# A change to a kernel

A Trainium2 kernel in Tile for eight cores. Each change is traced through the code before it is run; then its result is given, and at the end why.

## The inputs

From the reference program:

~~~python
D_MODEL = 1024
BATCH = 1
SEQ = 512
DEPTH = 2
CHUNK = 64
MIX_WIDTH = D_MODEL
SSM_WIDTH = MIX_WIDTH // 2
SSM_GROUP_CH = 16
SSM_GROUPS = SSM_WIDTH // SSM_GROUP_CH
SSM_STATE = 64
DT_MIN = 1e-3
DT_MAX = 1e-1
ATTN_WIDTH = MIX_WIDTH - SSM_WIDTH
HEAD_DIM = 64
N_HEADS = ATTN_WIDTH // HEAD_DIM
Q_BLOCK = 128
IN_WIDTH = SSM_WIDTH + 3 * ATTN_WIDTH + N_HEADS
PEER_HEADS = 8
PEER_N_KEYS = 128
PEER_EXPERTS = PEER_N_KEYS * PEER_N_KEYS
PEER_TOPK = 16
PEER_QUERY_DIM = 128
PEER_HALF = PEER_QUERY_DIM // 2
PEER_BLOCK = 128
RMS_EPS = 1e-6
kernel_name = "hybrid_s5_fox_peer_trunk"
~~~

The reference program's inputs, by name, type and shape, before any split over the cores:

~~~text
x: bfloat16 [1, 512, 1024]
norm1_g: bfloat16 [2, 1024]
w_in: bfloat16 [2, 1024, 2056]
ssm_lambda_re: bfloat16 [2, 32, 64]
ssm_lambda_im: bfloat16 [2, 32, 64]
ssm_log_dt: bfloat16 [2, 32]
ssm_b_re: bfloat16 [2, 32, 64, 16]
ssm_b_im: bfloat16 [2, 32, 64, 16]
ssm_c_re: bfloat16 [2, 32, 16, 64]
ssm_c_im: bfloat16 [2, 32, 16, 64]
ssm_d: bfloat16 [2, 32, 16]
ssm_w_glu: bfloat16 [2, 512, 512]
ssm_b_glu: bfloat16 [2, 512]
fox_b_f: bfloat16 [2, 8]
g_ssm_out: bfloat16 [2, 512]
g_attn_out: bfloat16 [2, 512]
w_o: bfloat16 [2, 1024, 1024]
norm2_g: bfloat16 [2, 1024]
peer_w_q: bfloat16 [2, 1024, 1024]
peer_keys: bfloat16 [2, 8, 2, 128, 64]
peer_u: bfloat16 [2, 16384, 1024]
peer_v: bfloat16 [2, 16384, 1024]
norm_f: bfloat16 [1024]
~~~

## The kernel

This version passes the check below. Parts that the changes do not touch are left out, as marked.

~~~python
import math
import concourse.bass as bass
from concourse import mybir
F32 = mybir.dt.float32
BF = mybir.dt.bfloat16
U32 = mybir.dt.uint32
ALU = mybir.AluOpType
ACTF = mybir.ActivationFunctionType
AX = mybir.AxisListType
RG = [list(range(8))]
EPS = 1e-6
NEG = -1e30
# ... lines 13 to 29 left out
def kernel(tc, ins, outs):
# ... lines 31 to 33 left out
    clk = dict(PE=0.0, ACT=0.0, DVE=0.0, POOL=0.0, SP=0.0, DMA=0.0)
    W, R, EV = {}, {}, {}
# ... lines 36 to 41 left out
    def free(ap):
        n = 1
        for d in ap.shape[1:]:
            n *= d
        return n
    def note(eng, outs, inns, cost, lat=0.12):
        t = clk[eng]
# ... lines 49 to 58 left out
        clk[eng] = t
# ... lines 60 to 65 left out
    class Eng:
        def __init__(self, e, name):
            self.e, self.n = e, name
        def __getattr__(self, op):
# ... lines 70 to 72 left out
            def g(*a, **k):
# ... lines 74 to 78 left out
                if self.n == "PE":
                    mv = k["rhs"] if op == "matmul" else inns[0]
                    c = free(k["rhs"]) if op == "matmul" else mv.shape[0]
# ... lines 82 to 98 left out
                return f(*a, **k)
            return g
    V, S, G, T = Eng(nc.vector, "DVE"), Eng(nc.scalar, "ACT"), Eng(nc.gpsimd, "POOL"), Eng(nc.tensor, "PE")
    def dma(out_, in_, q="SP"):
        n = free(out_) * out_.shape[0] * 2
        t = clk[q] = clk[q] + 0.5
        for v in (W.get(nm(out_)), R.get(nm(out_))):
            if v:
# ... lines 107 to 113 stand in the diff
    def sig(name, *deps):
        EV[name] = max([now[0]] + [W[nm(x)][0] for x in deps])
    def ready(need):
        t = 0.0
        for x in need or ():
            if isinstance(x, str):
                if x not in EV:
                    return None
# ... lines 122 to 125 left out
    def run(gens):
        st = [[g, None] for g in gens]
        while st:
# ... lines 129 to 140 left out
            now[0] = max(now[0], clk["PE"])
    with ExitStack() as es:
        const = es.enter_context(tc.sbuf_pool(name="const", bufs=1))
        wts = es.enter_context(tc.sbuf_pool(name="wts", bufs=1, reuse_waits="tile"))
        ssm = es.enter_context(tc.sbuf_pool(name="ssm", bufs=1))
        big = es.enter_context(tc.sbuf_pool(name="big", bufs=1, reuse_waits="tile"))
        work = es.enter_context(tc.sbuf_pool(name="work", bufs=1, reuse_waits="tile"))
        two = es.enter_context(tc.sbuf_pool(name="two", bufs=2, reuse_waits="tile"))
        uv_ = es.enter_context(tc.sbuf_pool(name="uv", bufs=16, reuse_waits="tile"))
        pmm = es.enter_context(tc.psum_pool(name="pmm", bufs=4))
        ppo = es.enter_context(tc.psum_pool(name="ppo", bufs=2))
        ptr = es.enter_context(tc.psum_pool(name="ptr", bufs=1))
        def mm_t(name="mm"):
            return pmm.tile([128, 512], F32, tag="mm", name=name)
        def mmb_t(name="mmb"):
            return pmm.tile([128, 1024], BF, tag="mm", name=name)
# ... lines 157 to 162 left out
        def gather(dst, src, pat, kind="rearrange"):
# ... lines 164 to 171 left out
            for d in dst:
                clk["DMA"] = max(clk["DMA"], t + 1.0) + free(d[:]) * d[:].shape[0] * (4 if d[:].dtype == F32 else 2) / 350e3
            for x in dst:
                W[nm(x)] = (clk["DMA"] + 1.2, "DMA")
            for x in src:
                R[nm(x)] = (clk["DMA"], "DMA")
# ... lines 178 to 186 left out
        pre = preS.enter_context(tc.sbuf_pool(name="pre", bufs=1, reuse_waits="tile"))
# ... lines 188 to 191 left out
        G.memset(wraw[:, :, 65:66], 0.0)
# ... lines 193 to 196 left out
        G.memset(identf[:], 1.0)
        G.affine_select(identf[:], identf[:], pattern=[[-1, 128]], compare_op=ALU.is_equal, fill=0.0, base=0, channel_multiplier=1)
# ... lines 199 to 201 left out
        G.memset(neghalf[:], -0.5)
        sg = const.tile([128, 1], F32, name="sg")
        G.memset(sg[0:64, :], 1.0)
        G.memset(sg[64:128, :], -1.0)
        ix = const.tile([128, 81], F32, name="ix")
        kw = dict(channel_multiplier=0, allow_small_or_imprecise_dtypes=True)
        G.iota(ix[:, 0:9], pattern=[[1, 9]], base=0, **kw)
        G.iota(ix[:, 9:17], pattern=[[-1, 8]], base=7, **kw)
        G.iota(ix[:, 17:81], pattern=[[1, 64]], base=0, **kw)
        iota_n = const.tile([128, 128], BF, name="iota_n")
        G.iota(iota_n[:], pattern=[[1, 128]], base=0, **kw)
        cmask = const.tile([128, 128], F32, name="cmask")
        G.memset(cmask[:], 0.0)
        G.affine_select(cmask[:], cmask[:], pattern=[[-1, 128]], compare_op=ALU.is_ge, fill=NEG, base=0, channel_multiplier=1)
        ones_c = const.tile([128, 1], F32, name="ones_c")
        G.memset(ones_c[:], 1.0)
        ones_b = const.tile([1, 128], BF, name="ones_b")
        G.memset(ones_b[:], 1.0)
        id2 = const.tile([64, 16], BF, name="id2")
        G.memset(id2[:], 0.0)
        selb = const.tile([128, 2, 32], BF, name="selb")
        G.memset(selb[:], 0.0)
        sel1 = const.tile([128, 16], F32, name="sel1")
        wpl = const.tile([128, 4, 240], BF, name="wpl")
        G.memset(wpl[:], 0.0)
# ... lines 227 to 231 left out
        MT = ssm.tile([128, 8, 128], F32, name="MT")
        Q1 = ssm.tile([128, 8, 8, 16], F32, name="Q1")
        Q2 = ssm.tile([128, 8, 8, 16], F32, name="Q2")
        WT = ssm.tile([128, 8, 128], F32, name="WT")
        WT2 = ssm.tile([128, 8, 128], F32, name="WT2")
        lam = pre.tile([8, 2, 128], BF, name="lam")
        for c_, nm_ in enumerate(("ssm_lambda_re", "ssm_lambda_im")):
            dma(lam[:, c_, 0:64], ins[nm_].rearrange("l g p -> (l g) p"), "ACT")
        ldt = pre.tile([128, 8], BF, name="ldt")
        dma(ldt[:], ins["ssm_log_dt"][:].rearrange("l g -> (l g)").unsqueeze(0).to_broadcast([128, 8]), "ACT")
        dd = pre.tile([8, 16], BF, name="dd")
        dma(dd[:], ins["ssm_d"][:].rearrange("l g h -> (l g) h"), "ACT")
# ... lines 244 to 248 left out
        for t_, a, b in ((X1b, "ssm_b_re", "ssm_b_im"), (X2b, "ssm_b_im", "ssm_b_re")):
            dma(t_[0:64], ins[a].rearrange("l g p h -> p (l g) h"), "POOL")
            dma(t_[64:128], ins[b].rearrange("l g p h -> p (l g) h"), "POOL")
# ... lines 252 to 260 left out
        for H in range(2):
            xb = work.tile([32, 1024], BF, tag=("th", "ysb")[H], name="xb")
            dma(xb[:], ins["x"][0, bass.ds(pid * 32 + 256 * H, 32), :])
            xbs.append(xb)
        def rstd_of(ssq, P, n, scale, name):
            t = two.tile([128, 4], F32, tag="rs", bufs=6, name=name)
            V.tensor_scalar(t[0:P, 0:n], ssq, scale, EPS, op0=ALU.mult, op1=ALU.add)
            r = two.tile([128, 4], F32, tag="rs", bufs=6, name=name + "r")
            G.tensor_tensor(r[0:P, 0:n], t[0:P, 0:n], neghalf[0:P, 0:n], op=ALU.pow)
            return r
        def sumsq(src, n, acc=None):
            P = src.shape[0]
            junk = work.tile([128, 1024], BF, tag="junk", name="junk")
            if acc is None:
                acc = two.tile([32, 1], F32, tag="ssq", bufs=6, name="ssq")[:]
            S.activation(junk[0:P, 0:n], src, ACTF.Square, accum_out=acc)
            return acc
        def trans8(src, gcol, hi, lo):
# ... lines 279 to 282 left out
            gb = gains[:, gcol : gcol + 8].unsqueeze(2).to_broadcast([128, 8, 32])
            if lo is None:
                V.tensor_tensor(hi, pv3, gb, op=ALU.mult)
                return
            t = work.tile([128, 8, 32], F32, tag="trt", name="trt")
            V.tensor_tensor(t[:], pv3, gb, op=ALU.mult)
            S.copy(hi, t[:])
            V.tensor_tensor(lo, t[:], hi, op=ALU.subtract)
# ... lines 291 to 298 stand in the diff
            for c_ in range(2):
                T.transpose(pp[:, 8 * c_ : 8 * c_ + 8], lam[:, c_, :], identb[0:8, 0:8])
            T.transpose(pp[:, 16:24], dd8[:].rearrange("n s h -> n (s h)"), identb[0:8, 0:8])
            lrli = pre.tile([128, 24], F32, name="lrli")
            V.tensor_copy(lrli[:], pp[:, 0:24])
            lr, li = lrli[:, 0:8], lrli[:, 8:16]
            lrd = pre.tile([128, 8], F32, name="lrd")
            V.tensor_tensor(lrd[:], lr, dt[:], op=ALU.mult)
# ... lines 307 to 309 left out
            def frac(dst, src, shape, t):
                V.tensor_scalar(t, src, MAGIC, MAGIC, op0=ALU.add, op1=ALU.subtract)
                V.tensor_tensor(dst, src, t, op=ALU.subtract)
# ... lines 313 to 318 left out
            def outer(dst, vec, lo, hi):
                n = hi - lo
                V.tensor_tensor(dst, vec.unsqueeze(2).to_broadcast([128, 8, n]), ix[:, lo:hi].unsqueeze(1).to_broadcast([128, 8, n]), op=ALU.mult)
            mag = pre.tile([128, 8, 17], F32, name="mag")
            outer(mag[:], lrd[:], 0, 17)
            S.activation(mag[:], mag[:], ACTF.Exp)
            outer(ang[:, 0, :, 0:17], tu[:], 0, 17)
            outer(ang[:, 0, :, 17:81], t8[:], 17, 81)
            fr3 = work.tile([128, 8, 81], F32, tag="fw", name="fr3")
# ... lines 328 to 330 left out
            S.activation(ang[:], ang[:], ACTF.Sin, scale=TWO_PI_LO)
            shared.update(lrli=lrli, mag=mag, ang=ang)
        def ssm_prep(l):
            ls = slice(4 * l, 4 * l + 4)
            lrli, mag, ang = shared["lrli"], shared["mag"][:, ls, :], shared["ang"][:, :, ls, :]
            lr, li, dcol = lrli[:, 4 * l : 4 * l + 4], lrli[:, 8 + 4 * l : 12 + 4 * l], lrli[:, 16:24]
            def pt_(shape, name):
                return pre.tile(shape, F32, tag=name, name=name)
            if l == 0:
                G.tensor_copy(CN[:, :, 1, 1, :], CN[:, :, 0, 0, :])
                G.tensor_copy(CN[:, :, 1, 0, :], CN[:, :, 0, 1, :])
# ... lines 342 to 345 left out
            CT1x = pt_([128, 4, 64], "CT1x")
            G.memset(CT1x[:], 0.0)
            CT2 = pt_([128, 4, 16], "CT2")
# ... lines 349 to 351 left out
            V.tensor_copy(CT2[:], pc[:, 64:128].rearrange("p (g h) -> p g h", h=16))
            CT1 = CT1x[:, :, 0:16]
            Pi = pt_([128, 4, 17], "Pi")
            Pr = pt_([128, 4, 17], "Pr")
            sPi = pt_([128, 4, 17], "sPi")
            yield [CT2]
            V.tensor_tensor(Pi[:], mag, ang[:, 0, :, 0:17], op=ALU.mult)
            V.tensor_tensor(Pr[:], mag, ang[:, 1, :, 0:17], op=ALU.mult)
            V.tensor_scalar(sPi[:], Pi[:], sg[:, 0:1], None, op0=ALU.mult)
            yield [sPi]
            sc = pt_([128, 8, 4], "sc")
            nr, den, q0, q1, zr, zi, szi, rden = [sc[:, k_, :] for k_ in range(8)]
            ar, ai = Pr[:, :, 1], Pi[:, :, 1]
# ... lines 365 to 368 left out
            yield [sc]
            V.tensor_scalar(nr, ar, 1.0, None, op0=ALU.subtract)
# ... lines 371 to 374 left out
            yield [sc]
            V.tensor_tensor(q0, ai, lr, op=ALU.mult)
            V.tensor_tensor(q1, nr, li, op=ALU.mult)
            V.tensor_tensor(zi, q0, q1, op=ALU.subtract)
            V.tensor_tensor(zi, zi, rden, op=ALU.mult)
            V.tensor_scalar(szi, zi, sg[:, 0:1], None, op0=ALU.mult)
            zrb, szb = zr.unsqueeze(2).to_broadcast([128, 4, 16]), szi.unsqueeze(2).to_broadcast([128, 4, 16])
            Bb1 = pt_([128, 4, 16], "Bb1")
            Bb2 = pt_([128, 4, 16], "Bb2")
            tb = pt_([128, 4, 16], "tb")
            X1, X2 = X1b[:, ls, :], X2b[:, ls, :]
            V.tensor_tensor(Bb1[:], X1, zrb, op=ALU.mult)
            V.tensor_tensor(tb[:], X2, szb, op=ALU.mult)
            V.tensor_tensor(Bb1[:], Bb1[:], tb[:], op=ALU.subtract)
# ... lines 389 to 393 left out
            Vp = pt_([128, 4, 15, 16], "Vp")
            G.memset(Vp[:, :, 8:15, :], 0.0)
            tq = work.tile([128, 4, 8, 16], F32, tag="fw", name="tq")
            SH = [128, 4, 8, 16]
            def pw(t, lo):
                return t[:, :, lo : lo + 8].unsqueeze(3).to_broadcast(SH)
            def hb(t):
                return t.unsqueeze(2).to_broadcast(SH)
# ... lines 402 to 407 stand in the diff
                T.transpose(pw_[:, 128 * g : 128 * g + 128], Vp[:, g, 0:8, :].rearrange("p e h -> p (e h)"), identf[:])
            pwv = pw_[:].rearrange("p (g a q) -> p g a q", g=4, a=2)
            S.copy(WT[:, ls, :], pw_[:].rearrange("p (g q) -> p g q", g=4))
            w2 = WT2[:, ls, :].rearrange("p g (a q) -> p g a q", a=2)
            S.copy(w2[:, :, 0, :], pwv[:, :, 1, :])
            S.activation(w2[:, :, 1, :], pwv[:, :, 0, :], ACTF.Copy, scale=-1.0)
            V.tensor_copy(SIN[:, ls, :], ang[:, 0, :, 17:81])
            V.tensor_copy(COS[:, ls, :], ang[:, 1, :, 17:81])
            V.tensor_copy(DEC[:, ls], mag[:, :, 8])
            khl = pre.tile([64, 4, 240], BF, tag="khl", name="khl")
            for gp_ in range(2):
# ... lines 419 to 423 left out
                S.copy(kv, pk[0:64, 0:480])
                V.tensor_tensor(kv[32:64], pk[32:64, 0:480], kv[32:64], op=ALU.subtract)
            yield [khl]
            pm = mm_t("pmT")
            for g in range(4):
                for s in range(8):
                    T.matmul(pm[:, 128 * g + 16 * s : 128 * g + 16 * s + 16], lhsT=khl[:, g, 16 * (7 - s) : 16 * (15 - s)], rhs=id2[:], start=True, stop=True)
            for g in range(4):
# ... lines 432 to 447 stand in the diff
        for H in range(2):
            hs.append(big.tile([32, 1024], F32, tag="h", bufs=2, name="h"))
        def start():
            ssq = const.tile([128, 4], F32, name="ssq4")
            xT = [big.tile([128, 8, 256], BF, tag="xall", bufs=2, name="xT") for H in range(2)]
            L[0]["x"] = xT
            yield [grow]
            gp = tr_t(BF)
            T.transpose(gp[:, 0:16], grow[:], identb[0:16, 0:16])
            V.tensor_copy(gains[:, 0:16], gp[:, 0:16])
            for t in range(4):
                sumsq(xnat[:, t, :], 1024, ssq[:, t : t + 1])
# ... lines 460 to 466 stand in the diff
            V.tensor_copy(rbc[:], r4[:])
            yield [wraw]
# ... lines 469 to 475 stand in the diff
            yield [rbc]
            prb = mm_t("prb")
            for t in range(4):
                T.matmul(prb[:, 128 * t : 128 * t + 128], lhsT=rbc[:, t : t + 1].to_broadcast([128, 128]), rhs=identf[:], start=True, stop=True)
            S.copy(RB, prb[:])
            sig("x0", whi)
        def small():
# ... lines 483 to 487 left out
            for H in range(2):
                G.tensor_copy(hs[H][:], xbs[H][:])
# ... lines 490 to 493 left out
            gp = tr_t(BF)
            T.transpose(gp[:, 0:32], grow2[:], identb[0:32, 0:32])
            V.tensor_copy(gains[:, 16:48], gp[:, 0:32])
        def loads(l):
            d = L[l]
            if l == 1:
                yield "proj0_1"
# ... lines 501 to 507 stand in the diff
            dma(d["bglu"][:], ins["ssm_b_glu"][l].unsqueeze(0))
            sig("wglu%d" % l, d["wglu"], d["bglu"])
            kn = two.tile([128, 8, 2, 64], BF, tag="ur", name="kn")
            dma(kn[:], ins["peer_keys"][l].rearrange("h a n d -> n h a d"))
            kbd = wts.tile([128, 8, 2, 128], BF, tag="kbd", name="kbd")
            d["kbd"] = kbd
            G.memset(kbd[:], 0.0)
# ... lines 515 to 520 left out
            S.copy(kbd[64:128, :, 1, :], pkv[64:128])
# ... lines 522 to 526 left out
            sig("wo%d" % l, d["wo"])
# ... lines 528 to 533 left out
            sig("loads%d" % l, d["wq"])
        def utrans(l):
            d = L[l]
            d["UT"] = []
            for e in range(16):
                if l == 1:
                    yield "v0_3_%d" % (e // 2)
                    ur = two.tile([128, 1024], BF, tag="ur", name="ur")
# ... lines 542 to 544 left out
                else:
                    EV["u0e%d" % e] = W["u0_%d" % e][0]
                    yield "u0e%d" % e
                    urv = ubuf[:, e % 8, :]
                pu = ut_t() if e % 2 == 0 else mmb_t("utr")
                for k in range(8):
                    T.transpose(pu[:, 128 * k : 128 * k + 128], urv[:, 128 * k : 128 * k + 128], identb[:])
                if l == 0 and e < 8:
# ... lines 553 to 560 stand in the diff
            sig("ut%d" % l)
        def norm1(l, H):
            d = L[l]
            yield "h%d_%d" % (l, H)
            h = hs[H]
            r = rstd_of(sumsq(h[:], 1024), 32, 1, 1.0 / 1024, "r1")
            yield [r]
            xn = work.tile([32, 1024], F32, tag="fw", name="xn")
# ... lines 569 to 571 left out
            xa = big.tile([128, 8, 8, 32], BF, tag="xall", bufs=2, name="xa")
            gather([xa], [xh], ["R p k t -> S p R k t"], "repeat")
            d.setdefault("x", []).append(xa)
            sig("x%d_%d" % (l, H), xa)
        def mixer(l, H):
            d = L[l]
# ... lines 578 to 581 left out
            if H == 1:
                yield "mix%d_0" % l
            W = d["w"]
            nA = len(W)
# ... lines 586 to 589 left out
            if H == 0:
# ... lines 591 to 593 left out
                G.memset(d["vaug"][:, :, 64:65], 1.0)
            kaug, vaug, Zall = d["kaug"], d["vaug"], d["Zall"]
            def proj(dst, c0, c1):
                i = 0
                for k in range(8):
                    for a in range(nA):
                        T.matmul(dst, lhsT=W[a][:, k, c0:c1], rhs=xm(k), start=(i == 0), stop=(i == 8 * nA - 1))
                        i += 1
            def scaled(dst, src, P0, P1, eng=None):
                if l == 0:
                    V.tensor_tensor(dst, src, RB[P0:P1, c_], op=ALU.mult)
                else:
                    S.copy(dst, src)
            pkf = mm_t("pkf")
            proj(pkf[0:65, 0:256], 0, 65)
            fw = work.tile([128, 4, 256], F32, tag="fw", name="fw")
            fa, fm, fr_ = [fw[64:65, q_, :] for q_ in range(3)]
# ... lines 611 to 614 left out
            S.preload_act_table_set("natural_log_exp_and_others")
            S.activation(fa, fsrc, ACTF.Abs, bias=fbf[64:65, l : l + 1])
            V.tensor_scalar(fm, fsrc, fbf[64:65, l : l + 1], 0.0, op0=ALU.add, op1=ALU.min)
            S.activation(fa, fa, ACTF.Exp, scale=-1.0)
            S.activation(fa, fa, ACTF.Ln, bias=1.0)
            scaled(kaug[0:64, c_], pkf[0:64, 0:256], 0, 64)
            V.tensor_tensor(fa, fa, fm, op=ALU.subtract)
            init = 0.0 if H == 0 else kaug[64:65, 255:256]
            V.tensor_tensor_scan(kaug[64:65, c_], ones_c[64:65, 0:1].to_broadcast([1, 256]), fa, init, op0=ALU.mult, op1=ALU.add)
# ... lines 624 to 626 left out
            qaug = work.tile([65, 256], F32, tag="qaug", name="qaug")
            G.memset(qaug[64:65, :], 8.0)
# ... lines 629 to 632 left out
            G.tensor_copy(uhl[0:64, :], utf[:])
            V.tensor_tensor(uhl[64:128, :], utf[:], uhl[0:64, :], op=ALU.subtract)
# ... lines 635 to 639 left out
            sig("proj%d_%d" % (l, H))
# ... lines 641 to 647 left out
            S.copy(Uc[:].rearrange("p g c -> p (g c)"), pu_[:, 0:128])
# ... lines 649 to 653 left out
            S.copy(va[:, :, 0:64], pvv)
            V.tensor_tensor(va[:, :, 65:129], pvv, va[:, :, 0:64], op=ALU.subtract)
            yield [kaug, qaug]
            Ps = []
            for jj in range(2):
# ... lines 659 to 662 left out
                mx = two.tile([128, 1], F32, tag="mx", name="mx")
                V.tensor_reduce(mx[:], ps[:, 0:n], axis=AX.X, op=ALU.max)
                nb = two.tile([128, 1], F32, tag="nb", name="nb")
                V.tensor_scalar(nb[:], mx[:], -0.125, None, op0=ALU.mult)
                P = two.tile([128, 512], BF, tag="P", name="P")
                S.activation(P[:, 0:n], ps[:, 0:n], ACTF.Exp, bias=nb[:, 0:1], scale=0.125)
# ... lines 669 to 678 left out
            ls = slice(4 * l, 4 * l + 4)
            pxv = px[:, 0:256].rearrange("p (a g c) -> p a g c", a=2, g=4)
            V.tensor_tensor(Z[:], pxv[:, 0], COS[:, ls, cs], op=ALU.mult)
            V.tensor_tensor(Z2[:], pxv[:, 1], SIN[:, ls, cs], op=ALU.mult)
            V.tensor_tensor(Z[:], Z[:], Z2[:], op=ALU.add)
            for g in range(4):
                n = 4 * l + g
                init = 0.0 if H == 0 else Zall[:, g, 31:32]
                V.tensor_tensor_scan(Zall[:, g, cs], DEC[:, n : n + 1].to_broadcast([128, 32]), Z[:, g, :], init, op0=ALU.mult, op1=ALU.add)
            ZC = work.tile([128, 4, 32], F32, tag="ZC", name="ZC")
            ZS = work.tile([128, 4, 32], F32, tag="ZS", name="ZS")
            if H == 0:
                G.memset(ZC[:, :, 0:1], 0.0)
                G.memset(ZS[:, :, 0:1], 0.0)
            o0 = 1 - H
            a0, a1 = (0, 31) if H == 0 else (31, 63)
            V.tensor_tensor(ZC[:, :, o0:32], Zall[:, :, a0:a1], COS[:, ls, a0:a1], op=ALU.mult)
            V.tensor_tensor(ZS[:, :, o0:32], Zall[:, :, a0:a1], SIN[:, ls, a0:a1], op=ALU.mult)
            yield Ps
            PT = work.tile([128, 4, 256], BF, tag="PT", name="PT")
            for jj in range(2):
                j = 2 * H + jj
                pt = tr_t(BF)
# ... lines 702 to 708 stand in the diff
                o_ = py[0:32, 128 * g : 128 * g + 128]
                T.matmul(o_, lhsT=Uc[:, g, :], rhs=MT[:, n, :], start=True, stop=False)
                T.matmul(o_, lhsT=ZC[:, g, :], rhs=Q1[:, n].rearrange("p s h -> p (s h)"), start=False, stop=False)
                T.matmul(o_, lhsT=ZS[:, g, :], rhs=Q2[:, n].rearrange("p s h -> p (s h)"), start=False, stop=True)
            ysb = work.tile([32, 8, 64], F32, tag="ysb", name="ysb")
            S.activation(ysb[:].rearrange("p s (g h) -> p g s h", g=4), py[0:32, :].rearrange("p (g s h) -> p g s h", g=4, s=8), ACTF.Gelu_apprx_tanh)
            yield [PT]
            att = work.tile([32, 8, 64], F32, tag="att", name="att")
            for jj in range(2):
# ... lines 718 to 725 left out
                rz = two.tile([32, 4, 1], F32, tag="rz", name="rz")
                V.reciprocal(rz[:], pov[:, :, 64:65])
                V.tensor_tensor(att[:, 4 * jj : 4 * jj + 4, :], pov[:, :, 0:64], rz[:].to_broadcast([32, 4, 64]), op=ALU.mult)
            ain = work.tile([32, 8, 64], F32, tag="ain", name="ain")
            sin_ = work.tile([32, 8, 64], F32, tag="sin", name="sin")
            gather([sin_, ain], [ysb, att], ["R (S q) s f -> S (q s) R f", "R t S f -> S t R f"])
            d["in%d" % H] = (sin_, ain)
            sig("mix%d_%d" % (l, H))
            sig("a2a%d_%d" % (l, H), ain, sin_)
        def token(l, H):
            d = L[l]
            hl = l == 0
            yield "a2a%d_%d" % (l, H)
            if H == 1:
                yield "tok%d_0" % l
            h = hs[H]
            sin_, ain = d["in%d" % H]
            gv = sin_[:].rearrange("p R f -> p (R f)")
            av = ain[:].rearrange("p R f -> p (R f)")
            pg = tr_t(F32)
            for k in range(4):
                T.transpose(pg[:, 32 * k : 32 * k + 32], gv[:, 128 * k : 128 * k + 128], identf[0:32, 0:32])
            ghl = work.tile([128, 2, 128], BF, tag="ghl", name="ghl")
# ... lines 749 to 754 stand in the diff
            nA = 2 if hl else 1
            for k in range(4):
                for a in range(nA):
                    T.matmul(pz[0:32, :], lhsT=ghl[:, a, 32 * k : 32 * k + 32], rhs=d["wglu"][:, k, :], start=False, stop=(k == 3 and a == nA - 1))
# ... lines 759 to 768 stand in the diff
            trans8(mixed, 32 + 8 * l, mhl[:, :, 0, :], mhl[:, :, 1, :] if hl else None)
            yield [mhl, "wo%d" % l]
            sq2 = []
            for hf in range(2):
                c_ = slice(512 * hf, 512 * hf + 512)
                pw2 = mm_t("pwo")
                for k in range(8):
                    lt = mhl[:, k].rearrange("p a t -> p (a t)") if hl else mhl[:, k, 0, :]
                    T.matmul(pw2[0 : 32 * nA, :], lhsT=lt, rhs=d["wo"][:, k, c_], start=(k == 0), stop=(k == 7))
                V.tensor_tensor(h[:, c_], h[:, c_], pw2[0:32, :], op=ALU.add)
                if hl:
                    V.tensor_tensor(h[:, c_], h[:, c_], pw2[32:64, :], op=ALU.add)
                sq2.append(sumsq(h[:, c_], 512))
            V.tensor_tensor(sq2[0], sq2[0], sq2[1], op=ALU.add)
            r2 = rstd_of(sq2[0], 32, 1, 1.0 / 1024, "r2")
            hn = work.tile([32, 1024], F32, tag="mixed", name="hn")
            V.tensor_scalar(hn[:], h[:], r2[0:32, 0:1], None, op0=ALU.mult)
            yield [hn]
            hh_ = work.tile([128, 8, 32], BF, tag="hh", name="hh")
            hlo = work.tile([128, 8, 32], BF, tag="hlo", name="hlo") if hl else None
            trans8(hn, 16 + 8 * l, hh_[:], hlo[:] if hl else None)
# ... lines 790 to 796 stand in the diff
            for hh in range(8):
                for k in range(8):
                    for a in range(nA):
                        T.matmul(pq[:, 32 * hh : 32 * hh + 32], lhsT=wq[:, k, 128 * hh : 128 * hh + 128], rhs=(hh_, hlo)[a][:, k, :], start=(k == 0 and a == 0), stop=(k == 7 and a == nA - 1))
# ... lines 801 to 808 stand in the diff
                for a in range(nA):
                    T.matmul(psc[32 * hg : 32 * hg + 32, 256 * h2_ : 256 * h2_ + 256], lhsT=qhl[:, a, hh, :], rhs=d["kbd"][:, hh].rearrange("p a n -> p (a n)"), start=(a == 0), stop=(a == nA - 1), tile_position=(0, 32 * hg))
            sc_ = work.tile([128, 4, 128], F32, tag="sc", name="sc")
# ... lines 812 to 825 stand in the diff
            cand = work.tile([128, 2, 16, 16], F32, tag="sc", name="cand")
            tv = top[:].rearrange("p (h a) i -> p h a i", a=2)
            SH4 = [128, 2, 16, 16]
# ... lines 829 to 843 stand in the diff
            S.activation(ex[:], ex[:], ACTF.Exp)
            es_ = work.tile([128, 2, 1], F32, tag="es", name="es")
            V.tensor_reduce(es_[:], ex[:], axis=AX.X, op=ALU.add)
            V.reciprocal(es_[:], es_[:])
            V.tensor_tensor(D[:, 2], ex[:], es_[:].to_broadcast([128, 2, 16]), op=ALU.mult)
            pij = work.tile([128, 2, 2, 16], U32, tag="pij", name="pij")
            V.tensor_scalar(pij[:, 0], pos[:], 4, None, op0=ALU.logical_shift_right)
            V.tensor_scalar(pij[:, 1], pos[:], 15, None, op0=ALU.bitwise_and)
            pijf = work.tile([128, 2, 2, 16], BF, tag="pijf", name="pijf")
# ... lines 853 to 865 stand in the diff
                    sl_ = slice(32 * hg, 32 * hg + 32)
                    T.transpose(pd[sl_, 32 * q_ : 32 * q_ + 32], D[sl_, q_].rearrange("p a b -> p (a b)"), identb[sl_, sl_], tile_position=(32 * hg, 32 * hg))
            DT = work.tile([128, 3, 32], F32, tag="DT%d" % H, name="DT")
            V.tensor_copy(DT[:].rearrange("p a b -> p (a b)"), pd[:, 0:96])
            d["DT%d" % H] = DT
            sig("dt%d_%d" % (l, H), DT)
        lateP = {}
        def prep1():
# ... lines 874 to 876 left out
            lateP["p"] = es.enter_context(tc.sbuf_pool(name="late", bufs=2, reuse_waits="tile"))
            sig("late")
        def u_stage(l, H):
            d = L[l]
            yield "hall%d_%d" % (l, H)
            if H == 1:
                yield "u%d_0" % l
            hall = d["hall%d" % H]
# ... lines 885 to 888 left out
            for e in range(16):
                if e % 2 == 0:
                    yield "ut%d_%d" % (l, e + 1)
                    pa = mm_t("pa")
                for k in range(8):
                    T.matmul(pa[:, 256 * (e % 2) : 256 * (e % 2) + 256], lhsT=d["UT"][e][:, k, :], rhs=hall[:, :, k, :], start=(k == 0), stop=(k == 7))
                if e % 2 == 1:
                    S.activation(act[:, e - 1 : e + 1, :].rearrange("p e t -> p (e t)"), pa[:], ACTF.Gelu_apprx_tanh)
                    if H == 1:
                        for e2 in (e - 1, e):
                            vt = uv_.tile([128, 1024], BF, tag="uv", name="vt")
# ... lines 900 to 902 left out
            sig("u%d_%d" % (l, H), act)
        def g_stage(l):
            d = L[l]
            yield "tok%d_1" % l
            yield "late"
            gbuf = big.tile([128, 4, 8, 16, 16], BF, tag="wo", name="gbuf")
            late = lateP["p"]
            for j in range(4):
                H = j // 2
                if j % 2 == 0:
                    yield "dt%d_%d" % (l, H)
                if j >= 2:
                    yield "c%d_%d" % (l, j - 2)
                DT = d["DT%d" % H]
                gs, gr = gbuf[:, j % 2], gbuf[:, 2 + j % 2]
                for b4 in range(4):
# ... lines 919 to 927 stand in the diff
                    pgt = mm_t("pgt")
                    for t4, (A, B) in enumerate(AB):
                        T.matmul(pgt[:, 128 * t4 : 128 * t4 + 128], lhsT=B[:], rhs=A[:], start=True, stop=True)
                    dst = gs.rearrange("p S n i -> p i (S n)")[:, 4 * b4 : 4 * b4 + 4, :]
                    S.copy(dst, pgt[:].rearrange("p (t n) -> p t n", t=4))
                    yield [gbuf] if b4 % 2 else None
                gather([gr], [gs], ["R p S n i -> S p R n i"])
                d["gr%d" % j] = gr
                sig("g%d_%d" % (l, j), gbuf)
        def c_stage(l):
            d = L[l]
            for j in range(4):
                H = j // 2
                yield "g%d_%d" % (l, j)
                yield "u%d_%d" % (l, H)
                if j >= 2:
                    yield "v%d_%d" % (l, j - 2)
                gr = d["gr%d" % j]
                cf = lateP["p"].tile([128, 16, 8, 16], BF, tag="cf", bufs=2, name="cf")
                av_ = d["act%d" % H][:].rearrange("p n (R j i) -> p R n j i", R=8, j=2)
                for R_ in range(8):
                    V.tensor_tensor(cf[:, :, R_, :], av_[:, R_, :, j % 2, :], gr[:, R_], op=ALU.mult)
                d["cf%d" % j] = cf
                sig("c%d_%d" % (l, j), cf)
        def v_stage(l):
            d = L[l]
            yield "u%d_1" % l
            for j in range(4):
                yield "c%d_%d" % (l, j)
                cf = d["cf%d" % j]
                po1 = po_t("po1")
                po2 = po_t("po2")
                for e in range(16):
                    for hf, pp_ in ((0, po1), (1, po2)):
                        T.matmul(pp_[:], lhsT=cf[:, e].rearrange("p R i -> p (R i)"), rhs=d["VT"][e][:, 512 * hf : 512 * hf + 512], start=(e == 0), stop=(e == 15))
                    if e % 2 == 1:
                        sig("v%d_%d_%d" % (l, j, e // 2))
# ... lines 965 to 971 stand in the diff
                sig("v%d_%d" % (l, j))
                sig("pr%d_%d" % (l, j), pr)
        def r_stage(l, H):
            d = L[l]
            yield "pr%d_%d" % (l, 2 * H)
            yield "pr%d_%d" % (l, 2 * H + 1)
            h = hs[H]
            for hf in range(2):
                c_ = slice(512 * hf, 512 * hf + 512)
                pp_ = mm_t("psum")
                for jj in range(2):
                    T.matmul(pp_[0:32, :], lhsT=selb[:, jj, :], rhs=d["pr%d" % (2 * H + jj)][:, c_], start=(jj == 0), stop=(jj == 1))
                V.tensor_tensor(h[:, c_], h[:, c_], pp_[0:32, :], op=ALU.add)
            sig("h%d_%d" % (l + 1, H), h)
        def final(H):
            yield "h2_%d" % H
            nfb = work.tile([32, 1024], BF, tag="sc", name="nfb")
            if True:
                dma(nfb[:], ins["norm_f"][:].unsqueeze(0).to_broadcast([32, 1024]))
            h = hs[H]
            r = rstd_of(sumsq(h[:], 1024), 32, 1, 1.0 / 1024, "rf")
# ... lines 993 to 995 left out
            gather([fall], [fo], ["R p d -> S p R d"], "repeat")
            yield [fall]
            nc.sync.dma_start(out=out[0, 256 * H : 256 * H + 256].rearrange("(R r) d -> r R d", r=32), in_=fall[:])
        def prep0():
# ... lines 1000 to 1002 left out
                V.tensor_tensor(wpl[:, g, 112:128], identf[:, 16 * g : 16 * g + 16], identf[:, 64 + 16 * g : 80 + 16 * g], op=ALU.add)
            yield [lam, ldt, dd]
            ssm_pre0()
            yield [CN, X1b, X2b]
            yield from ssm_prep(0)
        with tc.manual_schedule(engines={mybir.EngineType.PE, mybir.EngineType.Activation, mybir.EngineType.DVE}):
            gens = [start(), prep0(), small(), loads(0)]
# ... lines 1010 to 1016 stand in the diff
            run(gens)
~~~

## The check

Each version is built for the chip and then run in the instruction-level simulator with its race detector on. The run must end, and the outputs must be finite and agree with the reference within bounds. A version can fail by a data race, a semaphore race, a deadlock, NaN or inf, wrong values, a read of memory that it has not written, or a refusal by the build. The simulator fills memory that was never written with NaN and refuses most reads of bytes that still belong to an earlier tile. Tile gives a tile its slot at its first write; tiles of one tag take their slots in the order in which the code first writes them, while other ready work may be reordered; a deadlock over slots is found when the kernel is built. The race detector takes semaphore waits and drains, with what follows from them, as order. Queue order serves between TensorE's matmuls and transposes, except in the row-tile case below; on another engine it does not order a compute instruction's write after an earlier compute instruction's read, whatever the distance. It also counts as data races, when nothing orders them, two engines on one PSUM bank and 32-partition quadrant, reads included; two matmuls from different row tiles of one tiling mode into one bank and quadrant; and two Pool instructions in which different Q7 cores both read or both write the same 16 partitions, the cores being counted from each operand's start partition. A wait on an engine's compute instruction covers its earlier compute instructions. Most reads of SBUF or PSUM bytes last written under another tensor's name are refused, padding included.

## Change 1, to the kernel above

~~~diff
--- before.py
+++ after.py
@@ -107,7 +107,8 @@
                 t = max(t, v[0])
         if q == "SP":
             clk[q] = t
-        clk["DMA"] = max(clk["DMA"], t) + max(0.05, n / 340e3)
+        c = n / 340e3 * (2.4 if out_.shape[-1] * 2 < 512 else 1.0)
+        clk["DMA"] = max(clk["DMA"], t) + max(0.05, c)
         W[nm(out_)] = (clk["DMA"] + 1.6, "DMA")
         {"SP": nc.sync, "ACT": nc.scalar, "POOL": nc.gpsimd}[q].dma_start(out=out_, in_=in_)
     now = [0.0]
@@ -291,8 +292,8 @@
         shared = {}
         def ssm_pre0():
             dd8 = pre.tile([8, 8, 16], BF, name="dd8")
-            G.tensor_copy(dd8[:], dd[:].unsqueeze(1).to_broadcast([8, 8, 16]))
-            G.tensor_copy(lam[:, :, 64:128], lam[:, :, 0:64])
+            V.tensor_copy(dd8[:], dd[:].unsqueeze(1).to_broadcast([8, 8, 16]))
+            V.tensor_copy(lam[:, :, 64:128], lam[:, :, 0:64])
             dt = pre.tile([128, 8], F32, name="dt")
             S.activation(dt[:], ldt[:], ACTF.Exp)
             pp = tr_t(BF)
@@ -402,6 +403,17 @@
             V.tensor_tensor(Vp[:, :, 0:8, :], pw(Pr, 9), hb(Bb1[:]), op=ALU.mult)
             V.tensor_tensor(tq[:], pw(sPi, 9), hb(Bb2[:]), op=ALU.mult)
             V.tensor_tensor(Vp[:, :, 0:8, :], Vp[:, :, 0:8, :], tq[:], op=ALU.subtract)
+            q1_, q2_ = Q1[:, ls], Q2[:, ls]
+            CT2n = pt_([128, 4, 16], "CT2n")
+            V.tensor_scalar(CT2n[:], CT2[:], -1.0, None, op0=ALU.mult)
+            tq = work.tile([128, 4, 8, 16], F32, tag="att", name="tq")
+            G.tensor_tensor(q1_, pw(Pr, 1), hb(CT1), op=ALU.mult)
+            G.tensor_tensor(tq[:], pw(Pi, 1), hb(CT2[:]), op=ALU.mult)
+            G.tensor_tensor(q1_, q1_, tq[:], op=ALU.subtract)
+            tq2 = work.tile([128, 4, 8, 16], F32, tag="ysb", name="tq2")
+            G.tensor_tensor(q2_, pw(Pr, 1), hb(CT2n[:]), op=ALU.mult)
+            G.tensor_tensor(tq2[:], pw(Pi, 1), hb(CT1), op=ALU.mult)
+            G.tensor_tensor(q2_, q2_, tq2[:], op=ALU.subtract)
             yield [Vp]
             pw_ = mm_t("pwT")
             for g in range(4):
@@ -432,16 +444,6 @@
                 n = 4 * l + g
                 V.scalar_tensor_tensor(MT[:, n, :], identf[:], dcol[:, n : n + 1], pm[:, 128 * g : 128 * g + 128], op0=ALU.mult, op1=ALU.add)
             yield [MT]
-            q1_, q2_ = Q1[:, ls], Q2[:, ls]
-            tq = work.tile([128, 4, 8, 16], F32, tag="fw", name="tq")
-            V.tensor_tensor(q1_, pw(Pr, 1), hb(CT1), op=ALU.mult)
-            V.tensor_tensor(tq[:], pw(Pi, 1), hb(CT2[:]), op=ALU.mult)
-            V.tensor_tensor(q1_, q1_, tq[:], op=ALU.subtract)
-            yield [Q1]
-            V.tensor_tensor(q2_, pw(Pr, 1), hb(CT2[:]), op=ALU.mult)
-            tq2 = work.tile([128, 4, 8, 16], F32, tag="fw", name="tq2")
-            V.tensor_tensor(tq2[:], pw(Pi, 1), hb(CT1), op=ALU.mult)
-            V.scalar_tensor_tensor(q2_, q2_, -1.0, tq2[:], op0=ALU.mult, op1=ALU.subtract)
             sig("prep%d" % l, WT2)
         L = [dict(), dict()]
         hs = []
@@ -460,7 +462,7 @@
                 p = mmb_t("xt")
                 for k in range(8):
                     T.transpose(p[:, 128 * k : 128 * k + 128], xnat[:, t, 128 * k : 128 * k + 128], identb[:])
-                V.tensor_copy(xT[t // 2][:, :, 128 * (t % 2) : 128 * (t % 2) + 128], p[:].rearrange("p (k c) -> p k c", k=8))
+                (V.tensor_copy if t % 2 else S.copy)(xT[t // 2][:, :, 128 * (t % 2) : 128 * (t % 2) + 128], p[:].rearrange("p (k c) -> p k c", k=8))
                 yield None
             r4 = rstd_of(ssq[:], 128, 4, 1.0 / 1024, "r4")
             rbc = const.tile([128, 4], F32, name="rbc")
@@ -469,7 +471,7 @@
             whi = wts.tile([128, 8, 258], BF, tag="whi", name="whi")
             L[0]["w"] = [whi, wlo0]
             for k in range(0, 8, 2):
-                wt_ = work.tile([128, 2, 258], F32, tag="sc", name="wt_")
+                wt_ = work.tile([128, 2, 258], F32, tag=("sc", "ain")[k // 2 % 2], name="wt_")
                 V.tensor_tensor(wt_[:], wraw[:, k : k + 2, :], gains[:, k : k + 2].unsqueeze(2).to_broadcast([128, 2, 258]), op=ALU.mult)
                 S.copy(whi[:, k : k + 2, :], wt_[:])
                 V.tensor_tensor(wlo0[:, k : k + 2, :], wt_[:], whi[:, k : k + 2, :], op=ALU.subtract)
@@ -501,7 +503,7 @@
                 whi = wts.tile([128, 8, 258], BF, tag="whi", name="whi")
                 load_wi(1, whi)
                 d["w"] = [whi]
-                yield "tok0_1"
+                yield "psc0_1"
             d["wglu"] = wts.tile([128, 4, 512], BF, tag="wglu", name="wglu")
             dma(d["wglu"][:], ins["ssm_w_glu"][l].rearrange("(k p) c -> p k c", p=128))
             d["bglu"] = wts.tile([1, 512], BF, tag="bglu", name="bglu")
@@ -553,8 +555,10 @@
                     load_u0(e + 8)
                 ut = uv_.tile([128, 8, 128], BF, tag="uv", name="ut")
                 utv = ut[:].rearrange("p k c -> p (k c)")
-                S.copy(utv[:, 0:512], pu[:, 0:512])
-                V.tensor_copy(utv[:, 512:1024], pu[:, 512:1024])
+                if l == 1 and e % 3 == 2:
+                    V.tensor_copy(utv, pu[:])
+                else:
+                    S.copy(utv, pu[:])
                 d["UT"].append(ut)
                 sig("ut%d_%d" % (l, e), ut)
                 yield [d["UT"][max(0, e - 1)]]
@@ -702,7 +706,7 @@
                 for kt in range(j + 1):
                     T.transpose(pt[:, 128 * kt : 128 * kt + 128], Ps[jj][:, 128 * kt : 128 * kt + 128], identb[:])
                 V.tensor_copy(PT[:, 0 : j + 1, 128 * jj : 128 * jj + 128], pt[:, 0 : 128 * (j + 1)].rearrange("p (k q) -> p k q", q=128))
-            yield [ZC, ZS, MT]
+            yield [ZC, ZS, MT, Q2]
             py = mm_t("py")
             for g in range(4):
                 n = 4 * l + g
@@ -749,6 +753,9 @@
             S.copy(ghl[:, 0], pg[:, 0:128])
             if hl:
                 V.tensor_tensor(ghl[:, 1], pg[:, 0:128], ghl[:, 0], op=ALU.subtract)
+            ra = rstd_of(sumsq(av, 512), 32, 1, 1.0 / 512, "ra")
+            mixed = work.tile([32, 1024], F32, tag="mixed", name="mixed")
+            V.tensor_scalar(mixed[:, 512:1024], av, ra[0:32, 0:1], None, op0=ALU.mult)
             yield [ghl, "wglu%d" % l]
             pz = mm_t("pz")
             T.matmul(pz[0:32, :], lhsT=ones_b[:, 0:32], rhs=d["bglu"][:], start=True, stop=False)
@@ -759,10 +766,7 @@
             th = work.tile([32, 512], F32, tag="th", name="th")
             S.activation(th[:], pz[0:32, :], ACTF.Tanh, scale=0.5)
             V.scalar_tensor_tensor(th[:], th[:], 1.0, gv, op0=ALU.add, op1=ALU.mult)
-            ra = rstd_of(sumsq(av, 512), 32, 1, 1.0 / 512, "ra")
             rs = rstd_of(sumsq(th[:], 512), 32, 1, 0.25 / 512, "rsm")
-            mixed = work.tile([32, 1024], F32, tag="mixed", name="mixed")
-            V.tensor_scalar(mixed[:, 512:1024], av, ra[0:32, 0:1], None, op0=ALU.mult)
             V.tensor_scalar(mixed[:, 0:512], th[:], rs[0:32, 0:1], 0.5, op0=ALU.mult, op1=ALU.mult)
             yield [mixed]
             mhl = work.tile([128, 8, 2, 32], BF, tag="mhl", name="mhl")
@@ -790,7 +794,8 @@
             hall = big.tile([128, 8, 8, 32], BF, tag="hall", bufs=2, name="hall")
             gather([hall], [hh_], ["R p k t -> S p R k t"], "repeat")
             d["hall%d" % H] = hall
-            yield [hh_, "loads%d" % l] + ([hlo] if hl else [])
+            sig("hall%d_%d" % (l, H), hall)
+            yield [hh_, "loads%d" % l] + ([hlo] if hl else []) + (["psc%d_0" % l] if H else [])
             qhl = work.tile([128, 2, 8, 32], BF, tag="qhl", name="qhl")
             pq = mm_t("pq")
             wq = d["wq"]
@@ -801,8 +806,17 @@
             S.copy(qhl[:, 0].rearrange("p h t -> p (h t)"), pq[:, 0:256])
             if hl:
                 V.tensor_tensor(qhl[:, 1].rearrange("p h t -> p (h t)"), pq[:, 0:256], qhl[:, 0].rearrange("p h t -> p (h t)"), op=ALU.subtract)
-            sig("hall%d_%d" % (l, H), hall)
-            yield [qhl]
+            d["qhl%d" % H] = qhl
+            sig("qhl%d_%d" % (l, H), qhl)
+            sig("tok%d_%d" % (l, H))
+        def router(l, H):
+            d = L[l]
+            hl = l == 0
+            nA = 2 if hl else 1
+            yield "qhl%d_%d" % (l, H)
+            if H == 1:
+                yield "rt%d_0" % l
+            qhl = d["qhl%d" % H]
             psc = mm_t("psc")
             for hh in range(8):
                 hg, h2_ = hh // 2, hh % 2
@@ -812,14 +826,21 @@
             S.copy(sc_[:].rearrange("p r n -> p (r n)"), psc[:])
             top = work.tile([128, 4, 16], F32, tag="top", name="top")
             tix = work.tile([128, 4, 16], U32, tag="tix", name="tix")
-            sig("tok%d_%d" % (l, H))
-            for q_ in range(4):
-                s2 = two.tile([128, 128], F32, tag="s2", name="s2")
-                V.max(top[:, q_, 0:8], sc_[:, q_, :])
-                V.max_index(tix[:, q_, 0:8], top[:, q_, 0:8], sc_[:, q_, :])
-                V.match_replace(s2[:], top[:, q_, 0:8], sc_[:, q_, :], NEG)
-                V.max(top[:, q_, 8:16], s2[:])
-                V.max_index(tix[:, q_, 8:16], top[:, q_, 8:16], s2[:])
+            sig("psc%d_%d" % (l, H))
+            for qq in range(0, 4, 2):
+                qs = (qq, qq + 1)
+                s2 = [two.tile([128, 128], F32, tag="c2", name="s2") for q_ in qs]
+                for q_ in qs:
+                    V.max(top[:, q_, 0:8], sc_[:, q_, :])
+                for q_ in qs:
+                    V.max_index(tix[:, q_, 0:8], top[:, q_, 0:8], sc_[:, q_, :])
+                for q_ in qs:
+                    V.match_replace(s2[q_ - qq][:], top[:, q_, 0:8], sc_[:, q_, :], NEG)
+                yield [s2[1]]
+                for q_ in qs:
+                    V.max(top[:, q_, 8:16], s2[q_ - qq][:])
+                for q_ in qs:
+                    V.max_index(tix[:, q_, 8:16], top[:, q_, 8:16], s2[q_ - qq][:])
                 yield [tix]
             tixf = work.tile([128, 4, 16], BF, tag="tixf", name="tixf")
             V.tensor_copy(tixf[:], tix[:])
@@ -829,15 +850,20 @@
             V.tensor_tensor(cand[:], tv[:, :, 0, :].unsqueeze(3).to_broadcast(SH4), tv[:, :, 1, :].unsqueeze(2).to_broadcast(SH4), op=ALU.add)
             best = work.tile([128, 2, 16], F32, tag="best", name="best")
             pos = work.tile([128, 2, 16], U32, tag="pos", name="pos")
+            cq = [cand[:, q_].rearrange("p i j -> p (i j)") for q_ in range(2)]
+            c2 = [two.tile([128, 256], F32, tag="c2", bufs=2, name="c2") for q_ in range(2)]
             for q_ in range(2):
-                cq = cand[:, q_].rearrange("p i j -> p (i j)")
-                c2 = two.tile([128, 256], F32, tag="c2", bufs=1, name="c2")
-                V.max(best[:, q_, 0:8], cq)
-                V.max_index(pos[:, q_, 0:8], best[:, q_, 0:8], cq)
-                V.match_replace(c2[:], best[:, q_, 0:8], cq, NEG)
-                V.max(best[:, q_, 8:16], c2[:])
-                V.max_index(pos[:, q_, 8:16], best[:, q_, 8:16], c2[:])
-                yield [pos]
+                V.max(best[:, q_, 0:8], cq[q_])
+            for q_ in range(2):
+                V.max_index(pos[:, q_, 0:8], best[:, q_, 0:8], cq[q_])
+            for q_ in range(2):
+                V.match_replace(c2[q_][:], best[:, q_, 0:8], cq[q_], NEG)
+            yield [c2[1]]
+            for q_ in range(2):
+                V.max(best[:, q_, 8:16], c2[q_][:])
+            for q_ in range(2):
+                V.max_index(pos[:, q_, 8:16], best[:, q_, 8:16], c2[q_][:])
+            yield [pos]
             D = work.tile([128, 3, 2, 16], BF, tag="D", name="D")
             ex = work.tile([128, 2, 16], F32, tag="ex", name="ex")
             V.tensor_tensor(ex[:], best[:], best[:, :, 0:1].to_broadcast([128, 2, 16]), op=ALU.subtract)
@@ -853,13 +879,15 @@
             V.tensor_copy(pijf[:], pij[:])
             txv = tixf[:].rearrange("p (h a) i -> p h a i", a=2)
             for a in range(2):
-                eq = two.tile([128, 2, 16, 16], BF, tag="c2", bufs=1, name="eq")
+                eq = two.tile([128, 2, 16, 16], BF, tag="c2", bufs=2, name="eq")
+                E_ = G
                 for q_ in range(2):
                     V.tensor_tensor(eq[:, q_], pijf[:, a, q_, :].unsqueeze(2).to_broadcast([128, 16, 16]), iota_n[:, 0:16].unsqueeze(1).to_broadcast([128, 16, 16]), op=ALU.is_equal)
-                V.tensor_tensor(eq[:], eq[:], txv[:, :, a, :].unsqueeze(2).to_broadcast(SH4), op=ALU.mult)
+                E_.tensor_tensor(eq[:], eq[:], txv[:, :, a, :].unsqueeze(2).to_broadcast(SH4), op=ALU.mult)
                 with nc.allow_low_precision("one-hot sums of small integers are exact"):
                     V.tensor_reduce(D[:, a], eq[:], axis=AX.X, op=ALU.add)
                 yield [D]
+            sig("rt%d_%d" % (l, H))
             pd = tr_t(BF)
             for q_ in range(3):
                 for hg in range(4):
@@ -919,9 +947,10 @@
                     AB = []
                     for t4 in range(4):
                         t_ = 16 * (j % 2) + 4 * b4 + t4
-                        A = late.tile([128, 128], BF, tag="A", bufs=7, name="A")
-                        B = late.tile([128, 128], BF, tag="B", bufs=7, name="B")
-                        V.tensor_scalar(A[:], iota_n[:], DT[:, 0, t_ : t_ + 1], None, op0=ALU.is_equal)
+                        pool_ = t4 % 2 == 1
+                        A = late.tile([128, 128], BF, tag="AP" if pool_ else "A", bufs=4, name="A")
+                        B = late.tile([128, 128], BF, tag="B", bufs=6, name="B")
+                        (G if pool_ else V).tensor_scalar(A[:], iota_n[:], DT[:, 0, t_ : t_ + 1], None, op0=ALU.is_equal)
                         V.tensor_scalar(B[:], iota_n[:], DT[:, 1, t_ : t_ + 1], DT[:, 2, t_ : t_ + 1], op0=ALU.is_equal, op1=ALU.mult)
                         AB.append((A, B))
                     yield [B]
@@ -965,7 +994,7 @@
                         yield None
                 part = lateP["p"].tile([128, 1024], BF, tag="part", name="part")
                 S.copy(part[:, 0:512], po1[:])
-                V.tensor_copy(part[:, 512:1024], po2[:])
+                S.copy(part[:, 512:1024], po2[:])
                 pr = lateP["p"].tile([128, 1024], BF, tag="pr", name="pr")
                 gather([pr], [part], ["R (S i) d -> S (R i) d"])
                 d["pr%d" % j] = pr
@@ -1010,7 +1039,7 @@
             for l in range(2):
                 if l == 1:
                     gens += [norm1(1, 0), norm1(1, 1)]
-                gens += [r_stage(l, 0), r_stage(l, 1), token(l, 0), token(l, 1), mixer(l, 0), mixer(l, 1), g_stage(l), c_stage(l)]
+                gens += [r_stage(l, 0), r_stage(l, 1), token(l, 0), token(l, 1), mixer(l, 0), mixer(l, 1), router(l, 0), router(l, 1), g_stage(l), c_stage(l)]
                 if l == 0:
                     gens += [loads(1)]
             gens += [prep1(), u_stage(0, 0), u_stage(0, 1), v_stage(0), u_stage(1, 0), u_stage(1, 1), v_stage(1), utrans(0), utrans(1), final(0), final(1)]
~~~

### Trace

1. Hunks in order.
 - (a) `dma`: the modelled cost gains a factor for short rows.
 - (b) `ssm_pre0`: `dd8` and the upper half of `lam` are copied by V instead of G.
 - (c) `ssm_prep`: Q1/Q2 move ahead of `yield [Vp]` onto G. `CT2n` is new in `pre`. `tq` goes to tag "att" and `tq2` to "ysb". The old block and its `yield [Q1]` go.
 - (d) `start`: even-t xT copies go to S. `wt_` alternates tags "sc"/"ain".
 - (e) `loads(1)` waits for "psc0_1".
 - (f) `utrans`: one engine evacuates all of `pu`.
 - (g) `mixer` also waits on Q2.
 - (h) `token`: `ra` and the upper half of `mixed` come before the GLU. The hall signal is earlier, H=1 waits for psc_0, and the function ends at qhl.
 - (i) `router` is new: paired top-k, tag "c2" with 2 buffers, the `eq` product on G.
 - (j) `g_stage`: odd A tiles on G, tag "AP".
 - (k) `v_stage`: `po2` copied by S.
 - (l) the gens list gains two routers per layer.

2. (a), (b). The cost only moves the trace-time clock. `V.tensor_copy(lam[:, :, 64:128], lam[:, :, 0:64])` reads columns 0..63 and writes 64..127. The source and destination are disjoint, so the Vector page's warning about overlapping operands in two-port modes does not apply. The sources come from the DMAs, and `prep0` yields `[lam, ldt, dd]` first.

3. (c), values. Old q2 = -(Pr·CT2) - Pi·CT1. New q2 = Pr·CT2n - Pi·CT1 with CT2n = -CT2, which is equal. Q1 keeps its formula. Shapes: `Q1[:, ls]` is [128,4,8,16]; `pw(Pr,1)` takes columns 1..8 of 17; `hb(CT1)` broadcasts [128,4,16]. All operands are F32 in SBUF, so the ban on Pool touching PSUM is respected. There are three free dims each, all starting at partition 0. Core k therefore serves partitions 16k..16k+15 in all six instructions, and no two cores meet on one group.

4. (c), who writes the inputs? Pr and Pi come from V before `yield [sPi]`; CT2 from V out of `pc`; CT2n from V just above; CT1x is memset by G and filled in unprinted lines before `CT1` is taken. The old code read the same names, and the G instructions still come later in trace order. Rebinding `tq` is harmless, since the "fw" one was last read by the Vp subtraction above.

5. (c), slots. att and ysb are [32,8,64] F32, 2048 B per partition; tq is 4·8·16·4 = 2048 B. "ysb" first holds `xb` for H=1, read by `G.tensor_copy(hs[H][:], xbs[H][:])` in `small`. If `tq2` is traced before that copy, can it lock? `tq2` waits for the copy, and the copy needs only xb's DMA and an `h` tile. Pool is not among the engines of `manual_schedule`, so the copy may go ahead. No cycle.

6. (c), layer 1. `tq` is first written after the two att tiles of layer 0. It then waits for the gather that reads att; that gather depends on DVE and ACT work of the mixer, none of which reads Q1/Q2 of layer 1. A later att waits for `tq`'s last reader on G, whose inputs V produced earlier. The chain runs one way.

7. (c) with (g). The removed `yield [Q1]` guarded nothing but pacing. The py matmuls read Q1 and Q2, and the list `[ZC, ZS, MT, Q2]` adds a model wait. Q2 is traced before MT, so its W entry exists whenever MT's does. In real time the tracked dependency orders PE after G.

8. (d). k = 0,2,4,6 gives tags sc, ain, sc, ain. `wt_` is 2·258·4 = 2064 B against 2048 for ain, so that slot grows by a few bytes; CT2n adds 256 B. The total cannot be formed from the printed lines, and the growth is small. The S copy of xT writes SBUF from one PSUM bank. Both xT halves are written before "x0".

9. (f), (k). `pu` is 1024 bf16, one 2 KiB bank, now read by one engine instead of ACT and DVE together. po2 is likewise read by S alone. Bank conflicts become fewer.

10. (h), `mixed`. It is first written before `yield [ghl, ...]`, and hn shares the tag with one buffer. Can another holder be traced during that yield? token(l,1) waits for "tok%d_0", now signalled at token's end, after hn's transposes. hn(l,H) comes after `trans8(mixed, ...)`. Columns 512..1023 and later 0..511 are all written before the transposes. `ra` is consumed before the yield, so its "rs" slot does not linger.

11. (h), qhl. Tag "qhl" has one buffer, and router(l,0) reads it in another generator. token(l,1) waits for "psc%d_0", signalled after the score matmuls, so the H=1 write is traced after every H=0 read. Layer 1: token(1,0) needs a2a1_0, which needs h1_0, pr0_1, g0_1 and hence dt0_0. router(0,1) is released by rt0_0 in the same segment that signals dt0_0, with its qhl ready since tok0_1, so its matmuls come long before.

12. (e). "psc0_1" follows the last read of `kbd` (router 0,1). `wq` and `wglu` are last read in token(0,1), which ends before that router can start. Reloading after psc0_1 therefore never queues ahead of a reader. Whether "wo" for layer 1 is delayed behind gbuf lies in left-out lines; the move makes loads(1) later than g_stage's own gate, not earlier.

13. (i), waits. token(l,0) gives qhl_0; router(l,0) gives psc_0, then rt_0; token(l,1) gives qhl_1; router(l,1) follows. There is no loop. The single-buffer tags sc, top, tix, pos, D and so on are held by one router at a time: rt_0 is signalled after the last `yield [D]`, and the `pd` transposes follow in the same segment.

14. (i), "c2". s2 takes the pool default of 2; c2 and eq say bufs=2; they agree. Order: qq=0 writes s2[0], s2[1], yields, and reads both; qq=2 the same; then c2[0], c2[1]; then eq for a=0 and a=1. Each reuse has its old tile's last read traced earlier. Bytes: 2·1024 now, against 1024 + 2·512 before. `match_replace` writes the whole 128 or 256 columns before `max` reads them.

15. (i), values and operands. Grouping the calls leaves each q_ chain intact: max, max_index, match_replace, max, max_index. On G, eq is bf16 0/1 times indices up to 127, which is exact. V writes both eq halves, G multiplies in place, V reduces; all of eq is SBUF starting at partition 0.

16. (j). Per b4 there are two A, two AP and four B; buffers are 4, 4, 6, all 256 B, 14 in total as before. The matmuls reading them are traced after `yield [B]` and before the next b4. The G tensor_scalar takes iota_n (bf16) and an F32 [128,1] scalar from DT, all SBUF. `yield [B]` does not model A from Pool, but that is only pacing.

17. (h), early hall signal. u_stage may now be traced before pq. Its `pa` tiles are filled and read between yields, as are pq and psc, so the four "mm" banks never hold a tile whose reader is traced after the fifth write. The tag of `act` is left out.

18. Weighing: no fault was met. What remains is unprinted lines (space, the waits in `loads` and `prep1`). The riskiest new access is `tq2` in xb's slot, closed by `G.tensor_copy(hs[H][:], xbs[H][:])` depending on nothing behind it. Next is qhl across generators, closed by the "psc%d_0" wait. A pass is forecast, with a slot deadlock as the first alternative.

Verdict before the run: it passes the check (chance of passing: 77 in 100).

### Result

The version passed the check.

## Why change 1 passed

A near version deadlocked:

~~~text
concourse.bass_interp.DeadlockException: Deadlock detected!
Tile kbd_1967 (needed by I-1968, InstMemset from kernel.py::99) is waiting for a slot of tag 'kbd' (without tag= or offset=, a tile's tag is its name) of pool 'wts' (bufs=1); all of that tag's slots are held by kbd_236.
Tile qaug_3300 (needed by I-3301, InstMemset from kernel.py::99) is waiting for a slot of tag 'qaug' (without tag= or offset=, a tile's tag is its name) of pool 'work' (bufs=1); all of that tag's slots are held by qaug_2911.
[cut]
~~~

From that version to this one:

~~~diff
--- before.py
+++ after.py
@@ -504,5 +504,5 @@
                 load_wi(1, whi)
                 d["w"] = [whi]
-                yield "tok0_1"
+                yield "psc0_1"
             d["wglu"] = wts.tile([128, 4, 512], BF, tag="wglu", name="wglu")
             dma(d["wglu"][:], ins["ssm_w_glu"][l].rearrange("(k p) c -> p k c", p=128))
~~~

The place that could break most easily is the reload of layer 1's weights. Tag "kbd" in `wts` has one slot, so the second `kbd`, first written by `G.memset(kbd[:], 0.0)`, must wait until layer 0's readers are done. Those readers are the score matmuls with `rhs=d["kbd"][:, hh]`, and this change moves them out of `token` into `router`.

`token` now signals "tok0_1" right after storing `qhl`, before router(0,1) has issued its matmuls. The near version still waits with `yield "tok0_1"`, so `loads(1)` can be written ahead of those reads. PE, Activation and DVE keep the written order; `loads(1)` goes on to `S.copy(kbd[64:128, :, 1, :], pkv[64:128])` into the new tile. That copy needs the slot, and the slot needs the score matmuls of router(0,1), which are written later and stand on PE behind work that can itself need ACT instructions behind the copy: likely the cycle. The message names `kbd_1967` waiting while `kbd_236` holds the slot; the `qaug` line is likely a consequence.

Here `yield "psc0_1"` is met only after router(0,1) has issued its score matmuls and the copy of `psc`. router(0,1) itself waits for "rt0_0", so both layer 0 readers come first. In the kernel before the change "tok0_1" was signalled after those matmuls. The rule comes from the code and the message.

On a chip. No chip run of this version is shown, and a pass in the simulator leaves that open.

The trace in hindsight. The forecast was right. Step 12 decided it: it ties "psc0_1" to the last `kbd` read, which the near run confirms. Its clause on the other two weights is right as well, since both are read before "qhl0_1".

Step 18 is not false but ranks the risks poorly: it calls `tq2` in the slot of `xb` the riskiest access and the `qhl` wait next, while the near version broke at `kbd`.

Step 14's bytes recount: two slots of 1024 against one of 1024 plus two of 512, so 2048 each. Step 16's 14 buffers of 256 B match too.

Steps 4, 8, 12, 17 and 18 lean on left-out lines for `CT1x`, space, "wo" and `act`; the pass settles these for the simulator.

To carry over. When reads of a single-slot tile move into another generator under `manual_schedule`, check that the signal releasing the tile's next first write is raised after those moved reads are issued.
